# Transformer encoder layer: full and banded attention, output projection, gated feed-forward network

A Trainium2 kernel in Tile, and a series of changes to it. Each change is traced through the code, then its result is given.

The kernel walks 16 tiles of 128 tokens: `prep` splits each input tile into high and low parts and computes its row scale, `proj` multiplies by `w_in`, and `rope` and `heads` produce rotated, transposed queries and keys. Banded attention for a tile is `bmax` (shift), `battn` (scores, exponentials, products), `brec` (reciprocal denominators, spread over rows through DRAM) and `bfin` (the multiply and the store to `OB`). `mix` interleaves these generators with TensorE streams by estimated time, while `chain` keeps its own members in sequence. Full attention runs from `take`, then `outproj`, `ffn_prep`, `gate_up` and `down` finish the layer. Tiles sit in tagged pool slots, and dependencies recorded from each access in code order give the semaphores between engines.

## The inputs

The reference program's inputs, by name, type and shape:

~~~text
x: float32 [1, 2048, 1024]
norm_mix_pre: float32 [1, 1024]
w_in: float32 [1, 1024, 1536]
q_norm_a: float32 [1, 64]
k_norm_a: float32 [1, 64]
sink_b: float32 [1, 8]
group_norm_a: float32 [1, 512]
group_norm_b: float32 [1, 512]
w_out: float32 [1, 1024, 1024]
norm_mix_post: float32 [1, 1024]
norm_ffn_pre: float32 [1, 1024]
w_gate: float32 [1, 1024, 2816]
w_up: float32 [1, 1024, 2816]
w_down: float32 [1, 2816, 1024]
norm_ffn_post: float32 [1, 1024]
~~~

## The kernel

This version passes the check below. Parts that the changes do not touch are left out, as marked.

~~~python
from contextlib import ExitStack
import numpy as np
import concourse.bass as bass
import concourse.tile as tile
from concourse import mybir
from concourse.masks import make_identity
from concourse._compat import with_exitstack
F32 = mybir.dt.float32
F32R = mybir.dt.float32r
AF = mybir.ActivationFunctionType
ALU = mybir.AluOpType
AX = mybir.AxisListType
PSUM = bass.MemoryType.PSUM
DRAM = bass.MemoryType.DRAM
P = 128
S = 2048
D = 1024
NT = S // P
NK = D // P
HD = 64
DFF = 2816
NFF = DFF // P
CH = 512
NCH = S // CH
TPC = CH // P
EPS = 1e-6
SAFE_SCORE = 40.0
BIG = 2.0 ** 40
AHEAD = 3
NPH = 6
NPL = 4
LATE = 3
HP = 0
GAP = 400
GAP2 = 1000
RC = 3
NM = 5
LAG = AHEAD + LATE + RC + NM + 2
POOL_KT = tuple(k for k in range(NT) if k not in (7, 14, 15))
DVE_HI = (2, 6, 10)
PREP_NS = 500
P1W = 16000
XP_NS = 400
MX_NS = 600
TAILW = 30000
EARLY = 4
EARLY_NS = 2000
KV_NS = 3500
ES_ROW = 96
B0 = 432
BLAG = 2
PB = 2
GU_ORDER = (1, 6, 2, 7, 5, 4, 3)
FX_P = (1, 6)
W_BUFS = 5
WD_BUFS = 18
TAIL = 3
XR = 3
E0 = 3
E1 = 12
def f32(ap):
    return ap.bitcast(F32)
def r32(ap):
    return ap.bitcast(F32R)
ROWS = (slice(0, HD), slice(HD, P))
def mix(*streams):
    live = [[0.0, total, gen] for total, gen in streams]
    while live:
        s = min(live, key=lambda e: e[0] / e[1])
        try:
            s[0] += next(s[2])
        except StopIteration:
            live.remove(s)
def chain(*gens):
    for g in gens:
        yield from g
class Layer:
    def __init__(self, ctx, tc, ins, out):
# ... lines 79 to 82 left out
        dram = ctx.enter_context(tc.tile_pool(name="dram", bufs=1, space=DRAM))
        def scratch(name, shape, n):
            return [dram.tile(shape, F32, name=f"{name}{i}") for i in range(n)]
# ... lines 86 to 98 left out
        cp = ctx.enter_context(tc.tile_pool(name="const", bufs=1))
        self.sm = ctx.enter_context(tc.tile_pool(name="small", bufs=3))
        self.ident = cp.tile([P, P], F32, name="ident")
        make_identity(nc, self.ident)
        self.z1 = cp.tile([P, P], F32R, name="z1")
        nc.vector.memset(f32(self.z1)[:, 0:HD], 0.0)
        nc.vector.memset(f32(self.z1)[:, HD:P], 1.0)
        self.ones2 = cp.tile([P, 2], F32, name="ones2")
        nc.vector.memset(self.ones2, 1.0)
        self.mhalf = cp.tile([P, 16], F32, name="mhalf")
        nc.vector.memset(self.mhalf, -0.5)
        self.sink_b = cp.tile([P, 8], F32, name="sink_b")
        self.sink_c = cp.tile([8, 1], F32, name="sink_c")
        self.flag = cp.tile([1, 1], mybir.dt.int32, name="flag")
        self.down_s = cp.tile([P, 1], F32, name="down_s")
        self.up_s = cp.tile([P, 1], F32, name="up_s")
        self.gg = cp.tile([P, 8], F32, name="gg")
        self.gpre = cp.tile([P, NK], F32, name="gpre")
        self.gf = cp.tile([P, NK], F32, name="gf")
    def pool(self, name, bufs=1, side="left", psum=False):
        kw = {"space": PSUM} if psum else {}
        c = ExitStack()
        p = c.enter_context(self.tc.tile_pool(name=name, bufs=bufs, side=side, reuse_waits="tile", **kw))
        return p, c.close
    def load(self, dst, src, eng=None):
        (eng or self.nc.sync).dma_start(out=dst, in_=src)
    def bcast_row(self, dst, src):
        self.load(dst, src.partition_broadcast(P))
    def rsqrt(self, out, ssq, n, w):
        nc = self.nc
        ms = self.sm.tile([P, 16], F32, tag="ms", name="ms")
        nc.vector.tensor_scalar(ms[:, :w], ssq, 1.0 / n, EPS, op0=ALU.mult, op1=ALU.add)
        nc.gpsimd.tensor_tensor(out, ms[:, :w], self.mhalf[:, :w], op=ALU.pow)
    def bank(self, pool, tag, bufs=1):
        return pool.tile([P, 512], F32, tag=tag, bufs=bufs, name=tag)
    def mm_bank(self):
        return self.bank(self.ps, "mm", 3)
    def run(self):
        nc, tc = self.nc, self.tc
        self.ps, close_ps = self.pool("ps", psum=True)
        self.bp, close_b = self.pool("bp", 2)
        ps_p, close_pp = self.pool("ps_p", psum=True, side="right")
        self.ps_p = ps_p
        self.wp, close_wp = self.pool("wp", 2)
# ... lines 143 to 149 left out
        self.b_consts()
        self.load_w_in(2, NK)
        for g in (self.prep(0), self.prep(1)):
            for _ in g:
                pass
        mix((2 * 15552, self.proj((0, 1))), (24000, self.wait(20000, self.prep(2))))
        for t in range(2, NT):
            b = []
            last = t == NT - 1
            if t == 2:
                b += [self.heads(0), self.late_rope(1), self.heads(1)]
            else:
                if t >= 3 and not last:
                    b += [self.battn(t - 3)]
                b += [self.heads(t - 1)]
                if t >= 3 and not last:
                    b += [self.brec(t - 3)]
            b += [self.prep(t + 1)] if t + 1 < NT else []
            if not last:
                b += [self.bmax(t - 2)]
                if t >= 3:
                    b += [self.bfin(t - 3)]
            mix((15552, self.proj((t,))), (P1W, chain(*b)))
        close_wq()
        close_pp()
        close_kv = self.open_kv(False)
        self.load_kv(0)
        mix((9000, chain(self.battn(NT - 4), self.heads(NT - 1), self.brec(NT - 4))),
            (9000, self.wait(EARLY_NS, self.take(EARLY))))
        self.load_kv(NT // 4 - 1)
        close_wp()
        self.ap, close_a = self.pool("ap", 2, side="right")
        tail = chain(*(g for t in range(NT - 3, NT) for g in (self.bmax(t), self.bfin(t - 1), self.battn(t), self.brec(t))),
                     self.bfin(NT - 1))
        mix((TAILW, tail), (36000, self.take(32 + LAG)))
        close_b()
        self.rest(close_a, close_kv, close_ps)
# ... lines 187 to 189 left out
    def general(self):
        self.ps, close_ps = self.pool("ps", psum=True)
        close_kv = self.open_kv(True)
        for q in range(NT // 4):
            self.load_kv(q)
        self.ap, close_a = self.pool("ap", 2, side="right")
        self.shifts()
        for _ in self.take(32 + LAG):
            pass
        self.rest(close_a, close_kv, close_ps)
    def rest(self, close_a, close_kv, close_ps):
        self.op, close_op = self.pool("op", 2)
        self.load_w_out()
        self.ffn_consts(self.op)
        early = {E0 + (i * E1) // 8: i for i in range(8)}
        for t in range(1, NT):
            side = [self.outproj(t - 1)]
            if t in early:
                side.append(self.ffn_prep(early[t], lambda: self.op.tile([P, D], F32, tag="xr", bufs=XR, name="xr"),
                                          lambda: self.bank(self.ps_a, "ow")))
            mix((33000, self.take(32 * t + 32 + LAG)), (11300 + 9 * GAP + 4 * GAP2 + 8 * PREP_NS * (len(side) - 1), chain(*side)))
        for _ in self.take(1 << 30):
            pass
        close_a()
        close_kv()
        close_ps()
        self.wg = self.i["w_gate"].rearrange("(k p) n -> p k n", p=P)
        self.wu = self.i["w_up"].rearrange("(k p) n -> p k n", p=P)
        self.fx, close_fx = self.pool("fx", side="right")
        self.ps_g, close_g = self.pool("ps_g", psum=True)
        self.ngu = 0
        for _ in self.outproj(NT - 1):
            pass
        close_op()
        self.close_pa()
        self.fl, close_fl = self.pool("fl")
        self.ps_h, close_h = self.pool("ps_h", psum=True, side="right")
        self.ffn_consts(self.fl)
        NJ = NFF // 2
        for c in range(2):
            X = {}
            def sweep(c=c, X=X):
                for j in range(NJ):
                    yield from self.gate_up(c, j, X, j == 0)
            if c == 0:
                prep = chain(*(self.ffn_prep(t, self.st, self.gu_bank) for t in range(8, NT)))
                mix((NJ * 56 * 648, sweep()), (8 * 9 * PREP_NS, self.wait(3000, prep)))
            else:
                for _ in sweep():
                    pass
        close_fl()
        close_fx()
        self.fd, close_fd = self.pool("fd", side="right")
        self.gfp = self.fd.tile([P, D], F32, tag="gfp", bufs=1, name="gfp")
        self.bcast_row(self.gfp, self.i["norm_ffn_post"])
        self.down()
        close_fd()
        close_h()
        close_g()
    def wait(self, ns, gen):
        yield ns
        yield from gen
    def small_consts(self):
        nc = self.nc
        gains = self.sm.tile([P, 2, HD], F32, tag="gains", bufs=1, name="gains")
        big = self.sm.tile([P, 4], F32, tag="big", bufs=1, name="big")
        for j, nm in enumerate(("q_norm_a", "k_norm_a")):
            self.bcast_row(gains[:, j], self.i[nm])
        nc.vector.tensor_tensor(gains, gains, gains, op=ALU.mult)
        nc.vector.tensor_reduce(big[:, 0:2], gains, axis=AX.X, op=ALU.max)
        nc.vector.tensor_tensor(big[:, 2:3], big[:, 0:1], big[:, 1:2], op=ALU.mult)
        nc.vector.tensor_scalar(big[:, 3:4], big[:, 2:3], (SAFE_SCORE / 8.0) ** 2, None, op0=ALU.is_gt)
        nc.vector.tensor_copy(self.flag, big[0:1, 3:4])
        nc.vector.tensor_scalar(self.down_s, big[:, 3:4], -1.0, 1.0, op0=ALU.mult, op1=ALU.add)
        nc.vector.tensor_scalar(self.down_s, self.down_s, 1.0 / BIG, None, op0=ALU.max)
        nc.vector.tensor_scalar(self.up_s, big[:, 3:4], BIG, 1.0, op0=ALU.mult, op1=ALU.max)
        self.load(self.gf, self.i["norm_ffn_pre"].rearrange("(k p) -> p k", p=P))
        self.bcast_row(self.sink_b, self.i["sink_b"])
# ... lines 268 to 272 left out
    def b_consts(self):
        nc, bp = self.nc, self.bp
        self.G = self.wp.tile([P, 2, 2, HD], F32, tag="G", bufs=1, name="G")
        for j, nm in enumerate(("q_norm_a", "k_norm_a")):
            self.bcast_row(self.G[:, j, 0, :], self.i[nm])
            self.bcast_row(self.G[:, j, 1, 0:32], self.i[nm][32:64])
            self.bcast_row(self.G[:, j, 1, 32:64], self.i[nm][0:32])
        nc.vector.tensor_scalar(self.G[:, 0], self.G[:, 0], 0.125, self.down_s, op0=ALU.mult, op1=ALU.mult)
        self.band = bp.tile([P, 3 * P], F32, tag="band", bufs=1, name="band")
        nc.gpsimd.memset(self.band, 0.0)
        for cs, sg in ((slice(0, P), 1), (slice(2 * P, 3 * P), -1)):
            nc.gpsimd.affine_select(out=self.band[:, cs], in_=self.band[:, cs], pattern=[[sg, P]],
                                    compare_op=ALU.is_ge, fill=-3.0e38, base=0, channel_multiplier=-sg)
        self.NR = 5
        self.VB = [bp.tile([P, 2, 2, P], F32R, tag=f"VB{r}", bufs=1, name=f"VB{r}") for r in range(self.NR)]
        self.K2B = [bp.tile([HD + 1, 2, P], F32R, tag=f"K2B{r}", bufs=1, name=f"K2B{r}") for r in range(self.NR)]
        for r in range(self.NR):
            nc.gpsimd.memset(f32(self.VB[r])[:, :, 0, HD:], 1.0)
            nc.gpsimd.memset(f32(self.VB[r])[:, :, 1, HD:], 0.0)
            nc.gpsimd.memset(f32(self.K2B[r])[HD:HD + 1], 1.0)
        self.va = [self.wp.tile([P, 2, 192], F32R, tag=f"va{r}", bufs=1, name=f"va{r}") for r in range(1)]
        self.K2A = [self.wp.tile([P, P], F32R, tag=f"K2A{r}", bufs=1, name=f"K2A{r}") for r in range(1)]
        for r in range(1):
            nc.gpsimd.memset(f32(self.va[r])[:, :, P:], 1.0)
        self.K1B, self.RB, self.R2B = {}, {}, {}
    def load_w_in(self, k0, k1):
        nc, wp = self.nc, self.wp
        w_in = self.i["w_in"].rearrange("(k p) n -> p k n", p=P)
        if k0 == 0:
            self.w_hi = self.wq.tile([P, NK, 1536], F32R, tag="w_hi", bufs=1, name="w_hi")
            self.w_lo = self.wq.tile([P, NK, 1536], F32R, tag="w_lo", bufs=1, name="w_lo")
        for k in range(k0, k1):
            for n in range(3):
                raw = self.bp.tile([P, 512], F32, tag=("pf", "ph", "pl")[n], bufs=(2, PB, PB)[n], name="wraw")
                if n < 2:
                    self.load(raw, w_in[:, k, 768 * n:768 * n + 512])
                    outs = [[w[:, k, n * 512:(n + 1) * 512].rearrange("p (q g d) -> p g q d", g=2, d=HD)[:, g]
                             for g in range(2)] for w in (self.w_hi, self.w_lo)]
                    srcs = [raw[:, g * 256:(g + 1) * 256].rearrange("p (q d) -> p q d", d=HD) for g in range(2)]
                else:
                    self.load(raw.rearrange("p (a c) -> p a c", a=2),
                              w_in[:, k].rearrange("p (a c) -> p a c", a=2)[:, :, 512:768])
                    outs = [[w[:, k, 1024:1536]] for w in (self.w_hi, self.w_lo)]
                    srcs = [raw]
                for src, hi, lo in zip(srcs, *outs):
                    nc.scalar.activation(hi, src, AF.Copy, scale=self.gpre[:, k:k + 1])
                    nc.vector.scalar_tensor_tensor(lo, src, self.gpre[:, k:k + 1], f32(hi),
                                                   op0=ALU.mult, op1=ALU.subtract)
    def load_x(self, t):
        if t < NT and t not in self.xts:
            if t == 1:
                x_t = self.wp.tile([P, 2, 640], F32, tag="nat", bufs=1, name="x_t")
                x_t = x_t.rearrange("p a b -> p (a b)")[:, 0:D].rearrange("p (k c) -> p k c", k=NK)
            else:
                x_t = self.wp.tile([P, NK, P], F32, tag="x", bufs=1, name="x_t")
            self.load(x_t, self.i["xt"][t])
            self.xts[t] = x_t
    def prep(self, t):
        nc, wp, sm = self.nc, self.wp, self.sm
        self.load_x(t)
        x_t = self.xts[t]
        tab = wp.tile([P, 4, HD], F32, tag="tab", name="tab")
        self.load(tab, self.i["rope"][t * P:(t + 1) * P])
        hl = []
        for h in range(2):
            xv = x_t[:, 4 * h:4 * h + 4]
            xh = wp.tile([P, 4, P], F32R, tag="xh", bufs=4, name="xh")
            xl = wp.tile([P, 4, P], F32R, tag="xl", bufs=4, name="xl")
            nc.scalar.activation(xh, xv, AF.Copy)
            nc.vector.tensor_tensor(xl, xv, f32(xh), op=ALU.subtract)
            hl.append((xh, xl))
            yield XP_NS
        nc.scalar.activation(x_t, x_t, AF.Square)
        yield XP_NS
        ssq = self.bank(self.ps, "oo", 2) if t == 2 else self.mm_bank()
        for k in range(NK):
            nc.tensor.matmul(ssq[:, 0:2], lhsT=x_t[:, k, :], rhs=self.ones2, start=(k == 0), stop=(k == NK - 1))
        rstd = sm.tile([P, 2], F32, tag="rstd", name="rstd")
        self.rsqrt(rstd[:, 0:1], ssq[:, 0:1], D, 1)
        nc.vector.tensor_scalar(rstd[:, 1:2], rstd[:, 0:1], 0.125, None, op0=ALU.mult)
        TA = wp.tile([P, 2, 2, HD], F32, tag="TA", bufs=2, name="TA")
        nc.gpsimd.tensor_tensor(TA, tab[:, 0:2].unsqueeze(1).broadcast_to([P, 2, 2, HD]), self.G, op=ALU.mult)
        self.pre[t] = (hl, rstd, tab, TA)
        self.load_x(t + 1)
    def proj(self, tiles):
        nc = self.nc
        pq = {}
        for j, t in enumerate(tiles):
            pq[t] = [self.bank(self.ps_p, "pp", 3) if j == 0 else self.mm_bank() for _ in range(3)]
        for k in range(NK):
            for j, (wn, first, last) in enumerate(((0, True, False), (1, False, False), (0, False, True))):
                w = (self.w_hi, self.w_lo)[wn]
                for t in tiles:
                    lhs = self.pre[t][0][k // 4][j // 2][:, k % 4, :]
                    for n in range(3):
                        nc.tensor.matmul(pq[t][n], lhsT=lhs, rhs=w[:, k, n * 512:(n + 1) * 512],
                                         start=(k == 0 and first), stop=(k == NK - 1 and last))
                    yield 648
        for j, t in enumerate(tiles):
            self.evac(t, pq[t])
            if j == 0:
                self.rope(t)
    def evac(self, t, pq):
        nc = self.nc
        rstd = self.pre[t][1]
        nat = self.wp.tile([P, 2, 640], F32, tag="nat", bufs=1, name="nat")
# ... lines 379 to 382 left out
        va = self.va[0]
        vb = self.VB[t % self.NR]
        for j, hi, lo in ((0, va[:, :, HD:P], va[:, :, 0:HD]), (1, vb[:, :, 0, 0:HD], vb[:, :, 1, 0:HD])):
            src = kv[:, j, P:2 * P].rearrange("p (g d) -> p g d", g=2)
            nc.scalar.activation(hi, src, AF.Copy, scale=rstd[:, 0:1])
            nc.vector.scalar_tensor_tensor(lo, src, rstd[:, 0:1], f32(hi), op0=ALU.mult, op1=ALU.subtract)
        self.load(self.VD[t // 4][t % 4], f32(va))
        self.nat[t] = nat
    def late_rope(self, t):
        self.rope(t)
        return
        yield
    def rope(self, t):
# ... lines 396 to 400 left out
        sq = wp.tile([P, 640], F32, tag="rs", bufs=1, name="sq")
        nc.scalar.activation(sq, a, AF.Square)
        ss = sm.tile([P, 10], F32, tag="ss", name="ss")
        nc.vector.tensor_reduce(ss, sq.rearrange("p (h d) -> p h d", d=HD), axis=AX.X, op=ALU.add)
        f = sm.tile([P, 10], F32, tag="f", name="f")
        self.rsqrt(f, ss, HD, 10)
        res = []
        for grp in (1, 0):
            if grp == 0:
                nc.vector.tensor_tensor(a3, a3, f.unsqueeze(2).broadcast_to([P, 10, HD]), op=ALU.mult)
            src = nat[:, grp, :].rearrange("p (h d) -> p h d", d=HD)
            rc = wp.tile([P, 640], F32, tag=f"rc{grp}", bufs=1, name="rc")
            rs = wp.tile([P, 640], F32, tag="rs", bufs=1, name="rs")
            rc3 = rc.rearrange("p (h d) -> p h d", d=HD)
            rs3 = rs.rearrange("p (h d) -> p h d", d=HD)
            if grp == 0:
                parts = ((slice(0, 8), TA[:, 0, 0, :], TA[:, 0, 1, :]), (slice(8, 10), TA[:, 1, 0, :], TA[:, 1, 1, :]))
            else:
                parts = ((slice(0, 10), tab[:, 2, :], tab[:, 3, :]),)
            for hs, C, Sn in parts:
                n = hs.stop - hs.start
                nc.gpsimd.tensor_tensor(rc3[:, hs], src[:, hs], C.unsqueeze(1).broadcast_to([P, n, HD]), op=ALU.mult)
                nc.vector.tensor_tensor(rs3[:, hs, 0:32], src[:, hs, 32:64],
                                        Sn[:, 0:32].unsqueeze(1).broadcast_to([P, n, 32]), op=ALU.mult)
                nc.vector.tensor_tensor(rs3[:, hs, 32:64], src[:, hs, 0:32],
                                        Sn[:, 32:64].unsqueeze(1).broadcast_to([P, n, 32]), op=ALU.mult)
            nc.vector.tensor_tensor(rc, rc, rs, op=ALU.add)
            res.append(rc3)
        self.roped = res[::-1]
    def heads(self, t):
        nc, wp, bp = self.nc, self.wp, self.bp
        ra, rb = self.roped
        RA = wp.tile([P, 2, 512], F32R, tag="RA", bufs=1, name="RA")
        RB = bp.tile([P, 2, 512], F32R, tag="RB", bufs=3, name="RB")
        tk = self.mm_bank()[:, 0:2 * P].rearrange("p (a c) -> p a c", a=2)
        for j, src in ((1, rb), (0, ra)):
            nc.tensor.transpose(out=tk[:, j, :], in_=src[:, 8:10, :].rearrange("p h d -> p (h d)"),
                                identity=self.ident)
        K1A = wp.tile([P, 2, P], F32R, tag="K1A", bufs=1, name="K1A")
        K2A = self.K2A[0]
        k2b = self.K2B[t % self.NR]
        dst = []
        for s in ((t - 4) // 4, t // 4, (t + 4) // 4):
            pos = t - (4 * s - 1)
            if 0 <= s < NT // 4 and 0 <= pos < 6:
                if s not in self.K1B:
                    self.K1B[s] = bp.tile([P, 2, 6 * P], F32R, tag="K1B", bufs=2, name="K1B")
                dst.append(self.K1B[s][:, :, pos * P:(pos + 1) * P])
        for g in range(2):
            for h in range(2):
                for d in dst:
                    nc.scalar.activation(d[ROWS[h], g, :], tk[ROWS[g], 1, :], AF.Copy)
                nc.scalar.activation(K1A[ROWS[h], g, :], tk[ROWS[g], 0, :], AF.Copy)
            nc.vector.tensor_tensor(k2b[0:HD, g, :], tk[ROWS[g], 1, :], f32(dst[0])[ROWS[g], g, :], op=ALU.subtract)
            nc.vector.tensor_tensor(K2A[ROWS[g], :], tk[ROWS[g], 0, :], f32(K1A)[ROWS[g], g, :], op=ALU.subtract)
        self.load(self.K1D[t // 4][t % 4], f32(K1A))
        self.load(self.K2D[t // 4][t % 4], f32(K2A))
        yield 218
        for src, R in ((rb, RB), (ra, RA)):
            tp = self.mm_bank()
            for p in range(4):
                nc.tensor.transpose(out=tp[:, p * P:(p + 1) * P],
                                    in_=src[:, 2 * p:2 * p + 2, :].rearrange("p h d -> p (h d)"), identity=self.ident)
            for g in range(2):
                nc.scalar.activation(R[ROWS[g], g, :], tp[ROWS[g]], AF.Copy)
                nc.vector.tensor_tensor(R[ROWS[1 - g], g, :], tp[ROWS[g]], f32(R)[ROWS[g], g, :], op=ALU.subtract)
            yield 436
        self.load(self.QA[t], f32(RA))
        self.RB[t] = RB
    def kwin(self, t, kb):
        pos = kb - (4 * (t // 4) - 1)
        return self.K1B[t // 4][:, :, pos * P:(pos + 1) * P]
    def bmax(self, t):
        nc, bp, sm = self.nc, self.bp, self.sm
        RB = self.RB[t]
        R2 = bp.tile([ES_ROW + 2, 2, 512], F32R, tag="R2B", bufs=1, name="R2B")
        for g in range(2):
            self.load(f32(R2)[0:HD, g, :], f32(RB)[ROWS[g], g, :])
        self.R2B[t] = R2
        lo = 1 if t == 0 else 0
        hi = 2 if t == NT - 1 else 3
        n = (hi - lo) * P
        s0 = (t % 4 + lo) * P
        seg = self.K1B[t // 4]
        mx = sm.tile([P, 8], F32, tag="mx", name="mx")
        for h in range(8):
            g, p = h // 4, h % 4
            sc = self.mm_bank()
            nc.tensor.matmul(sc[:, 0:n], lhsT=RB[:, g, p * P:(p + 1) * P], rhs=seg[:, g, s0:s0 + n],
                             start=True, stop=True)
            nc.vector.tensor_tensor_reduce(out=sc[:, 0:n], in0=sc[:, 0:n], in1=self.band[:, lo * P:hi * P],
                                           op0=ALU.add, op1=ALU.max, scale=1.0, scalar=-3.0e38,
                                           accum_out=mx[:, h:h + 1])
            yield 163
        nc.vector.tensor_tensor(mx, mx, self.sink_b, op=ALU.max)
        yield MX_NS
        tp = self.mm_bank()
        nc.tensor.transpose(out=tp[0:8, 0:P], in_=mx, identity=self.ident)
        mr = bp.tile([8, P], F32R, tag="mr", bufs=1, name="mr")
        nc.scalar.activation(mr, tp[0:8, 0:P], AF.Copy, scale=-1.0)
        es = bp.tile([8, P], F32, tag="es", bufs=1, name="es")
        nc.scalar.activation(es, f32(mr), AF.Exp, bias=self.sink_c)
        eh = bp.tile([8, 2, P], F32R, tag="eh", bufs=1, name="eh")
        nc.scalar.activation(eh[:, 0, :], es, AF.Copy)
        nc.vector.tensor_tensor(eh[:, 1, :], es, f32(eh)[:, 0, :], op=ALU.subtract)
        self.load(f32(R2)[HD:HD + 1].rearrange("o g (p c) -> o (g p) c", p=4), f32(mr))
        for j in range(2):
            self.load(f32(R2)[ES_ROW + j:ES_ROW + j + 1].rearrange("o g (p c) -> o (g p) c", p=4), f32(eh)[:, j, :])
        yield 109
    def battn(self, t):
        nc, bp = self.nc, self.bp
        RB, R2 = self.RB.pop(t), self.R2B.pop(t)
        kbs = [kb for kb in (t - 1, t, t + 1) if 0 <= kb < NT]
        units = [(g, kb) for g in range(2) for kb in kbs]
        oT = bp.tile([P, 512], F32, tag="oT", bufs=1, name="oT")
        cmp = self.sm.tile([16, HD], F32, tag="cmp", bufs=2, name="cmp")
        rb = bp.tile([P, 512], F32, tag="den", bufs=1, name="rb")
        pend, O = {}, {}
        for u in range(len(units) + BLAG):
            if u < len(units):
                g, kb = units[u]
                sc = self.mm_bank()
                nc.tensor.matmul(sc, lhsT=self.kwin(t, kb)[:, g, :], rhs=RB[:, g, :], start=True, stop=False)
                nc.tensor.matmul(sc, lhsT=self.K2B[kb % self.NR][:, g, :], rhs=R2[0:HD + 1, g, :], start=False, stop=True)
                pf = bp.tile([P, 512], F32, tag="pf", bufs=2, name="pf")
                nc.scalar.activation(pf, sc, AF.Exp)
                if kb != t:
                    sg = 1 if kb > t else -1
                    pv = pf.rearrange("p (h c) -> p h c", h=4)
                    nc.gpsimd.affine_select(out=pv, in_=pv, pattern=[[0, 4], [sg, P]], compare_op=ALU.is_ge,
                                            fill=0.0, base=0, channel_multiplier=-sg)
                ph = bp.tile([P, 512], F32R, tag="ph", bufs=PB, name="ph")
                pl = bp.tile([P, 512], F32R, tag="pl", bufs=PB, name="pl")
                nc.scalar.activation(ph, pf, AF.Copy)
                nc.vector.tensor_tensor(pl, pf, f32(ph), op=ALU.subtract)
                pend[u] = ph, pl
                yield 432 if u >= BLAG else B0
            if u >= BLAG:
                g, kb = units[u - BLAG]
                ph, pl = pend.pop(u - BLAG)
                f, l = kb == kbs[0], kb == kbs[-1]
                if f:
                    O[g] = self.bank(self.ps, "oo", 2)
                V = self.VB[kb % self.NR]
                nc.tensor.matmul(O[g], lhsT=V[:, g, 0, :], rhs=ph, start=f, stop=False)
                nc.tensor.matmul(O[g], lhsT=V[:, g, 1, :], rhs=ph, start=False, stop=False)
                nc.tensor.matmul(O[g], lhsT=V[:, g, 0, :], rhs=pl, start=False, stop=False)
                if l:
                    nc.tensor.matmul(O[g], lhsT=self.z1[ES_ROW:ES_ROW + 2, :], rhs=R2[ES_ROW:ES_ROW + 2, g, :],
                                     start=False, stop=True)
                    self.den_row(rb, O[g], cmp, g)
                    nc.scalar.activation(oT[ROWS[g]], O[g][0:HD], AF.Copy)
                yield 648
        self.bend[t] = oT, cmp, rb
    def brec(self, t):
        oT, cmp, rb = self.bend[t]
        self.recip(cmp, self.RDB[t])
        self.spread(rb, self.RDB[t])
        yield 100
    def bfin(self, t):
        oT, cmp, rb = self.bend.pop(t)
        self.nc.vector.tensor_tensor(oT, oT, rb, op=ALU.mult)
        self.load(self.OB[t], oT)
        yield 100
    def open_kv(self, general):
        self.shifted = general
        self.ps_a, self.close_pa = self.pool("ps_a", psum=True, side="right")
        self.stream = self.attn()
        self.unit = 0
        self.kv, close_kv = self.pool("kv", 2, side="right")
        ap = self.kv
        self.K1 = ap.tile([P, NT, 2, P], F32R, tag="K1", bufs=1, name="K1")
        self.K2 = ap.tile([P, NT, P], F32R, tag="K2", bufs=1, name="K2")
        self.V = ap.tile([P, NT, 2, 192], F32R, tag="V", bufs=1, name="V")
        self.qt, self.fin = {}, {}
        self.nxy, self.ns = 0, 0
        self.kv_done = set()
        self.load_q(0)
        return close_kv
    def load_kv(self, q):
        if q in self.kv_done:
            return
        self.kv_done.add(q)
        ts = slice(4 * q, 4 * q + 4)
        self.load(f32(self.K1)[:, ts], self.K1D[q].rearrange("t p g c -> p t g c"))
        self.load(f32(self.K2)[:, ts], self.K2D[q].rearrange("t p c -> p t c"))
        self.load(f32(self.V)[:, ts], self.VD[q].rearrange("t p g c -> p t g c"))
    def shifts(self):
        nc, ap, sm = self.nc, self.ap, self.sm
        for t in range(NT):
            RA = [self.kv.tile([P, 512], F32R, tag="pha", bufs=NPH, name="RAs") for g in range(2)]
            for g in range(2):
                self.load(f32(RA[g]), self.QA[t][:, g, :])
            mx = sm.tile([P, 8, 4], F32, tag="mx4", name="mx4")
# ... lines 595 to 601 left out
            m1 = sm.tile([P, 8], F32, tag="mx", name="m1")
# ... lines 603 to 605 left out
            mr = self.ap.tile([8, P], F32R, tag="mrs", bufs=1, name="mrs")
# ... lines 607 to 610 left out
        self.ones_row = ap.tile([1, P], F32R, tag="ones_row", bufs=1, name="ones_row")
        nc.vector.memset(f32(self.ones_row), 1.0)
    def load_q(self, t):
        if t >= NT or t in self.qt:
            return
        R1 = self.kv.tile([P, 2, 512], F32R, tag="R1", name="R1")
        self.load(f32(R1), self.QA[t])
        self.qt[t] = R1
        if t > 0 and self.shifted:
            self.load_shift(t)
    def load_shift(self, t):
        self.sh_row[t] = self.ap.tile([1, 2, 512], F32R, tag="shr", name="shr")
        self.load(f32(self.sh_row[t]).rearrange("o g (p c) -> o (g p) c", p=4),
                  self.SH[t].rearrange("(o h) c -> o h c", o=1))
    def s_bank(self, t):
        self.ns += 1
        if t == 0:
            return self.bank(self.ps_a, "ow") if self.ns % 2 == 0 else self.mm_bank()
        return self.bank(self.ps_a, "a1") if self.ns % 4 == 0 else self.mm_bank()
    def xy_banks(self, t):
# ... lines 631 to 636 left out
        return r
    def take(self, stop):
        while self.unit < stop:
            try:
                with self.tc.high_priority(offset=HP):
                    c = next(self.stream)
            except StopIteration:
                return
            yield c
    def den_row(self, rb, src, cmp, g):
        row = rb[HD * g:HD * g + 1]
        self.nc.scalar.activation(row, src[HD:HD + 1], AF.Copy)
        self.load(cmp[8 * g:8 * g + 8], row.rearrange("o (c x) -> o c x", x=HD))
    def recip(self, cmp, scratch):
        self.nc.vector.reciprocal(cmp, cmp)
        self.load(scratch, cmp)
    def spread(self, rb, scratch):
        for g in range(2):
            src = scratch[8 * g:8 * g + 8].rearrange("(o c) x -> o (c x)", o=1)
            self.load(rb[ROWS[g]], src.broadcast_to([HD, 512]))
    def normalize(self, o, den, j):
        cs = slice(j * P, (j + 1) * P)
        self.nc.vector.reciprocal(den[:, cs], den[:, cs])
        self.nc.vector.tensor_tensor(o[:, cs], o[:, cs], den[:, cs], op=ALU.mult)
    def attn(self):
# ... lines 662 to 664 left out
        for u in range(len(units) + AHEAD + LATE + 6):
            self.unit = u
            if u < len(units):
# ... lines 668 to 682 left out
                ph = self.kv.tile([P, 512], F32R, tag="pha", bufs=NPH, name="pha")
                pl = self.kv.tile([P, 512], F32R, tag="pla", bufs=NPL, name="pla")
# ... lines 685 to 689 left out
                if kt in POOL_KT:
# ... lines 691 to 693 left out
                    elif a.dtype == F32R:
                        acc[t, g] = self.kv.tile([P, 512], F32, tag="acc", name="acc")
# ... lines 696 to 700 left out
            if 0 <= u - AHEAD < len(units):
# ... lines 702 to 706 left out
                X, Y = XY[t, g]
# ... lines 708 to 711 left out
                if l:
                    if g == 0:
                        out[t] = (self.ap.tile([P, 512], F32, tag="oa", bufs=2, name="oa"),
                                  self.ap.tile([P, 512], F32, tag="dena", bufs=1, name="dena"),
                                  self.sm.tile([16, HD], F32, tag="cmp", bufs=2, name="cmpa"))
# ... lines 717 to 721 left out
            if u in later:
                t, g = later.pop(u)
                oa, den, cmp = out[t]
                X, Y = XY.pop((t, g))
                a = acc.pop((t, g))
                ah = self.ap.tile([P, 512], F32R, tag="aha", bufs=1, name="aha")
                al = self.ap.tile([P, 512], F32R, tag="ala", bufs=1, name="ala")
# ... lines 729 to 758 left out
    def load_w_out(self):
        nc, op = self.nc, self.op
        self.wo_hi = op.tile([P, 8, D], F32R, tag="wo_hi", bufs=1, name="wo_hi")
        self.wo_lo = op.tile([P, 8, D], F32R, tag="wo_lo", bufs=1, name="wo_lo")
        for j in range(8):
            raw = op.tile([P, D], F32, tag="xr", bufs=XR, name="woraw")
            for h in range(2):
                r0 = 512 * (j // 4) + 256 * h + HD * (j % 4)
                self.load(raw[ROWS[h]], self.i["w_out"][r0:r0 + HD])
            nc.scalar.activation(self.wo_hi[:, j], raw, AF.Copy, scale=self.gg[:, j:j + 1])
            nc.vector.scalar_tensor_tensor(self.wo_lo[:, j], raw, self.gg[:, j:j + 1], f32(self.wo_hi[:, j]),
                                           op0=ALU.mult, op1=ALU.subtract)
    def outproj(self, t):
        nc, op, sm = self.nc, self.op, self.sm
        ob = op.tile([P, 512], F32, tag="ob", bufs=1, name="ob")
        self.load(ob, self.OB[t])
        gs = self.bank(self.ps_a, "ow")
        hl = []
        for j, o in ((1, ob), (0, self.fin.pop(t))):
            h_ = op.tile([P, 512], F32R, tag="oh", name="oh")
            l_ = op.tile([P, 512], F32R, tag="ol", name="ol")
            nc.vector.tensor_copy(h_, o)
            yield GAP
            nc.vector.tensor_tensor(l_, o, f32(h_), op=ALU.subtract)
            yield GAP
            sq = op.tile([P, 512], F32, tag="sqo", bufs=1, name="sqo")
            nc.scalar.activation(sq, o, AF.Square)
            yield GAP
            rd = op.tile([P, P], F32, tag="rd", bufs=1, name="rd")
            nc.vector.tensor_reduce(rd, sq.rearrange("p (h c) -> p c h", h=4), axis=AX.X, op=ALU.add)
            nc.tensor.matmul(gs[:, 2 * j:2 * j + 2], lhsT=rd, rhs=self.ones2, start=True, stop=True)
            hl.append((h_, l_))
            yield 430
        hl = hl[::-1]
        rg = sm.tile([P, 4], F32, tag="rg", name="rg")
        self.rsqrt(rg, gs[:, 0:4], 512, 4)
        mix_ = op.tile([P, D], F32, tag="mix", bufs=1, name="mix")
        for n in range(2):
            cs = slice(n * 512, (n + 1) * 512)
            for j in range(2):
                h_, l_ = hl[j]
                ps = self.bank(self.ps_a, "ow")
                for p in range(4):
                    pc = slice(p * P, (p + 1) * P)
                    k = 4 * j + p
                    nc.tensor.matmul(ps, lhsT=h_[:, pc], rhs=self.wo_hi[:, k, cs], start=(p == 0), stop=False)
                    yield 216
                    nc.tensor.matmul(ps, lhsT=h_[:, pc], rhs=self.wo_lo[:, k, cs], start=False, stop=False)
                    yield 216
                    nc.tensor.matmul(ps, lhsT=l_[:, pc], rhs=self.wo_hi[:, k, cs], start=False, stop=(p == 3))
                    yield 216
                yield GAP2
                if j == 0:
                    nc.scalar.activation(mix_[:, cs], ps, AF.Copy, scale=rg[:, 0:1])
                else:
                    nc.vector.scalar_tensor_tensor(mix_[:, cs], ps, rg[:, 2:3], mix_[:, cs],
                                                   op0=ALU.mult, op1=ALU.add)
                yield GAP
        self.load(self.MX[t], mix_)
    def ffn_consts(self, pool):
        self.gpost = pool.tile([P, D], F32, tag="gpost", bufs=1, name="gpost")
        self.bcast_row(self.gpost, self.i["norm_mix_post"])
    def ffn_prep(self, t, tile, bank):
# ... lines 822 to 828 left out
        s2 = sm.tile([P, 2], F32, tag="s2", name="s2")
        r2 = sm.tile([P, 2], F32, tag="r2", name="r2")
# ... lines 831 to 859 left out
        T = nc.gpsimd.tensor_tensor
# ... lines 861 to 868 left out
    X_SRC = {1: (0, 0), 2: (0, 1), 3: (1, 0), 7: (1, 1), 6: (1, 2), 5: (1, 3), 4: (1, 4)}
    def x_combo(self, c, p):
        nc = self.nc
        pool = self.fx if p in FX_P else self.fl
        xh = pool.tile([P, 4, CH], F32R, tag=f"xh{p}", bufs=1, name=f"xh{p}")
        xl = pool.tile([P, 4, CH], F32R, tag=f"xl{p}", bufs=1, name=f"xl{p}")
# ... lines 875 to 886 left out
    def st(self):
        return self.fl.tile([P, D], F32, tag="st", bufs=4, name="st")
    def w_load(self, w, j):
        nc, fx = self.nc, self.fx
        raw = fx.tile([P, NK, 2 * P], F32, tag="wraw", bufs=2, name="wraw")
        self.load(raw, w[:, :, 2 * P * j:2 * P * (j + 1)])
        A = {(r, s): raw[:, 4 * s:4 * s + 4, r * P:(r + 1) * P] for r in (0, 1) for s in (0, 1)}
        S = {i: fx.tile([P, 4, P], F32, tag=f"s{i}", bufs=1, name=f"s{i}") for i in range(1, 5)}
        self.sums(nc.gpsimd, S, A[0, 0], A[0, 1], A[1, 0], A[1, 1])
        return {1: A[0, 0], 2: A[0, 1], 3: S[4], 4: A[1, 1], 5: S[1], 6: S[2], 7: S[3]}
    def sums(self, eng, S, a11, a12, a21, a22):
        eng.tensor_tensor(S[1], a21, a22, op=ALU.add)
        eng.tensor_tensor(S[2], S[1], a11, op=ALU.subtract)
        eng.tensor_tensor(S[3], a11, a21, op=ALU.subtract)
        eng.tensor_tensor(S[4], a12, S[2], op=ALU.subtract)
    def gate_up(self, c, j, X, fresh):
        nc, fx = self.nc, self.fx
        gate = {}
        for u, w in enumerate((self.wg, self.wu)):
            ops = self.w_load(w, j)
            o = {}
            def sb(name, bufs):
                return fx.tile([P, CH], F32, tag=f"{name}{u}", bufs=bufs, name=name)
# ... lines 910 to 916 left out
            for p in GU_ORDER:
# ... lines 918 to 920 left out
                wh = fx.tile([P, 4, P], F32R, tag="wh", bufs=W_BUFS, name="wh")
                wl = fx.tile([P, 4, P], F32R, tag="wl", bufs=W_BUFS, name="wl")
# ... lines 923 to 953 left out
        S = dict(zip((1, 2, 3, 4), (o["11"], o["12"], o["21"], o["22"])))
# ... lines 955 to 957 left out
    def gu_bank(self):
        self.ngu += 1
        return self.bank(self.ps_g, "gu", 5) if self.ngu % 8 < 5 else self.bank(self.ps_h, "gv", 3)
    NJ = NFF // 2
    B_SRC = {1: (0, 0), 2: (1, 0), 3: (1, 1)}
    def wd_quarter(self, j, r, n):
        st = self.fd.tile([P, CH], F32, tag="wdr", bufs=4, name="wdr")
        f = 2 * j + r
        self.load(st, self.i["w_down"][f * P:(f + 1) * P, n * CH:(n + 1) * CH])
        return st
    def wd_combo(self, p, j):
# ... lines 969 to 971 left out
        elif p == 5:
            src = self.T[j] = fd.tile([P, CH], F32, tag=f"T{j}", bufs=1, name=f"T{j}")
# ... lines 974 to 983 left out
        wh = fd.tile([P, CH], F32R, tag="wdh", bufs=WD_BUFS, name="wdh")
        wl = fd.tile([P, CH], F32R, tag="wdl", bufs=WD_BUFS, name="wdl")
# ... lines 986 to 988 left out
    def a_combo(self, p, c, j):
        nc, fd = self.nc, self.fd
        st = fd.tile([P, CH], F32, tag="ar", bufs=3, name="ar")
        self.load(st, self.AC[c][j][:, p - 1])
        ah = fd.tile([P, CH], F32R, tag="ah", bufs=4, name="ah")
        al = fd.tile([P, CH], F32R, tag="al", bufs=4, name="al")
        nc.scalar.activation(ah, st, AF.Copy)
        nc.vector.tensor_tensor(al, st, f32(ah), op=ALU.subtract)
        return ah, al
    def down_product(self, p, c, W, last=False):
        nc = self.nc
        acc = [self.gu_bank() for _ in range(4)]
# ... lines 1001 to 1016 left out
    def down(self):
        nc, fd = self.nc, self.fd
        self.T, W = {}, {}
        C = [[fd.tile([P, 4, CH], F32, tag=f"C{c}{i}", bufs=1, name=f"C{c}{i}") for i in range(4)] for c in range(2)]
        V = nc.vector.tensor_tensor
        for p in (1, 5, 6, 7, 4):
# ... lines 1023 to 1039 left out
            W = {}
# ... lines 1041 to 1047 left out
        W = {}
# ... lines 1049 to 1054 left out
    def finish(self, t, y0, y1):
        nc, fd, sm = self.nc, self.fd, self.sm
        x_t = fd.tile([P, D], F32, tag="x2", bufs=2, name="x2f")
        self.load(x_t, self.X2[t])
        sq = sm.tile([P, 2], F32, tag="fsq", name="fsq")
        s1 = sm.tile([P, 1], F32, tag="fs1", name="fs1")
        r = sm.tile([P, 1], F32, tag="fr", name="fr")
        for n, y in enumerate((y0, y1)):
            junk = fd.tile([P, CH], F32, tag="junk", bufs=1, name="junkf")
# ... lines 1064 to 1072 left out
def encoder_layer(ctx: ExitStack, tc: tile.TileContext, ins, out):
    Layer(ctx, tc, ins, out).run()
_INS = ["x", "norm_mix_pre", "w_in", "q_norm_a", "k_norm_a", "sink_b", "group_norm_a", "group_norm_b", "w_out",
        "norm_mix_post", "norm_ffn_pre", "w_gate", "w_up", "w_down", "norm_ffn_post"]
def rope_tables():
    rows = S // 64
    row = np.repeat(np.arange(rows, dtype=np.float32), 64)
    col = np.tile(np.arange(64, dtype=np.float32), rows)
# ... lines 1081 to 1090 left out
def kernel(**inputs):
# ... lines 1092 to 1101 left out
    for name in _INS + ["rope", "xt"]:
        a = arrays[f"in_{name}_dram"]
        args[name] = nc.dram_tensor(f"in_{name}_dram", a.shape, mybir.dt.from_np(a.dtype), kind="ExternalInput").ap()
    out = nc.dram_tensor("out_0_dram", (S, D), F32, kind="ExternalOutput").ap()
# ... lines 1106 to 1110 left out
~~~

## The check

Each version is built for the chip and then run in the instruction-level simulator with its race detector on. The run must end, and the outputs must be finite and agree with the reference within bounds. A version can fail by a data race (a PSUM bank conflict among them), a semaphore race, a deadlock, NaN or inf, wrong values, a read of memory that it has not written, or a refusal by the build. The simulator fills memory that was never written with NaN and refuses most reads of bytes that still belong to an earlier tile. Tile gives a tile its slot at its first write; tiles of one tag take their slots in the order in which the code first writes them, while other ready work may be reordered; a deadlock over slots is found when the kernel is built.

## Change 1, to the kernel above

~~~diff
--- before.py
+++ after.py
@@ -167,20 +167,19 @@
             b += [self.prep(t + 1)] if t + 1 < NT else []
             if not last:
                 b += [self.bmax(t - 2)]
-                if t >= 3:
-                    b += [self.bfin(t - 3)]
             mix((15552, self.proj((t,))), (P1W, chain(*b)))
         close_wq()
         close_pp()
         close_kv = self.open_kv(False)
         self.load_kv(0)
-        mix((9000, chain(self.battn(NT - 4), self.heads(NT - 1), self.brec(NT - 4))),
-            (9000, self.wait(EARLY_NS, self.take(EARLY))))
+        b = chain(self.battn(NT - 4), self.bfin(NT - 4), self.bmax(NT - 3), self.battn(NT - 3),
+                  self.heads(NT - 1), self.bfin(NT - 3))
+        mix((24000, b), (24000, self.wait(EARLY_NS, self.take(EARLY))))
         self.load_kv(NT // 4 - 1)
         close_wp()
         self.ap, close_a = self.pool("ap", 2, side="right")
-        tail = chain(*(g for t in range(NT - 3, NT) for g in (self.bmax(t), self.bfin(t - 1), self.battn(t), self.brec(t))),
-                     self.bfin(NT - 1))
+        tail = chain(self.bmax(NT - 2), self.battn(NT - 2), self.bfin(NT - 2),
+                     self.bmax(NT - 1), self.battn(NT - 1), self.bfin(NT - 1))
         mix((TAILW, tail), (36000, self.take(32 + LAG)))
         close_b()
         self.rest(close_a, close_kv, close_ps)
@@ -201,7 +200,7 @@
         self.op, close_op = self.pool("op", 2)
         self.load_w_out()
         self.ffn_consts(self.op)
-        early = {E0 + (i * E1) // 8: i for i in range(8)}
+        early = {6 + (i * 8) // 8: i for i in range(8)}
         for t in range(1, NT):
             side = [self.outproj(t - 1)]
             if t in early:
~~~

The change drops the loop's `bfin` calls, rebuilds the sequence after the loop from `bmax`, `battn`, `bfin` and `heads` with no `brec`, and moves the `early` schedule. Two things are to be checked: whether every `OB[t]` that `outproj` loads has been written by a `bfin(t)`, and whether all rows of `rb` hold the spread reciprocals of the denominators when `bfin` multiplies `oT` by them.

Loop trips `t` = 3 to 14 still run `battn(t - 3)` and `brec(t - 3)`, covering tiles 0 to 11. From the loop to `self.rest(close_a, close_kv, close_ps)`, `bfin` is now called for `NT - 4` to `NT - 1`, tiles 12 to 15. `outproj(0)` in `rest` therefore loads `OB[0]` with no store before it, and `OB[1]` to `OB[11]` are in the same state. This fault is likely met second: in the code `rest` stands after `close_b()` and `bfin(12)` stands before it.

`rb` has tag `den` with `bufs=1`. In `battn(12)` it is written by two `den_row` calls through `row = rb[HD * g:HD * g + 1]`: rows 0 and 64. The full fill is `self.spread(rb, self.RDB[t])` in `brec`, and `self.battn(NT - 4), self.bfin(NT - 4)` puts no `brec(12)` between the two. `bfin(12)` multiplies `oT` by all 128 rows. The other 126 rows of the one slot still hold the bytes of the `rb` from `battn(11)`, filled by `brec(11)`, so the read touches an earlier tile's memory.

Verdict: it reads memory that it has not written, or goes out of bounds.

Result: the version read memory that it had not written, or went out of bounds.

~~~text
RuntimeError: Attempt to read data for sbuf tensor rb_4900 (id: 714) accessed memory that's potentially conflicting with
  - rb_4435 (line 516, id: 652)
~~~

## Change 2, to the kernel above

~~~diff
--- before.py
+++ after.py
@@ -50,6 +50,7 @@
 B0 = 432
 BLAG = 2
 PB = 2
+PF = 2
 GU_ORDER = (1, 6, 2, 7, 5, 4, 3)
 FX_P = (1, 6)
 W_BUFS = 5
@@ -154,33 +155,27 @@
                 pass
         mix((2 * 15552, self.proj((0, 1))), (24000, self.wait(20000, self.prep(2))))
         for t in range(2, NT):
-            b = []
-            last = t == NT - 1
             if t == 2:
-                b += [self.heads(0), self.late_rope(1), self.heads(1)]
+                b = [self.heads(0), self.late_rope(1), self.heads(1), self.bmax(0)]
             else:
-                if t >= 3 and not last:
-                    b += [self.battn(t - 3)]
-                b += [self.heads(t - 1)]
-                if t >= 3 and not last:
-                    b += [self.brec(t - 3)]
-            b += [self.prep(t + 1)] if t + 1 < NT else []
-            if not last:
-                b += [self.bmax(t - 2)]
-                if t >= 3:
-                    b += [self.bfin(t - 3)]
+                b = [self.bfin(t - 3), self.bmax(t - 2)]
+            if t + 1 < NT:
+                b.append(self.prep(t + 1))
+            if t > 2:
+                b.append(self.heads(t - 1))
+            b += [self.battn(t - 2), self.brec(t - 2)]
             mix((15552, self.proj((t,))), (P1W, chain(*b)))
         close_wq()
         close_pp()
         close_kv = self.open_kv(False)
         self.load_kv(0)
-        mix((9000, chain(self.battn(NT - 4), self.heads(NT - 1), self.brec(NT - 4))),
+        mix((12000, chain(self.bfin(NT - 3), self.bmax(NT - 2), self.heads(NT - 1), self.battn(NT - 2),
+                          self.brec(NT - 2))),
             (9000, self.wait(EARLY_NS, self.take(EARLY))))
         self.load_kv(NT // 4 - 1)
         close_wp()
         self.ap, close_a = self.pool("ap", 2, side="right")
-        tail = chain(*(g for t in range(NT - 3, NT) for g in (self.bmax(t), self.bfin(t - 1), self.battn(t), self.brec(t))),
-                     self.bfin(NT - 1))
+        tail = chain(self.bmax(NT - 1), self.bfin(NT - 2), self.battn(NT - 1), self.brec(NT - 1), self.bfin(NT - 1))
         mix((TAILW, tail), (36000, self.take(32 + LAG)))
         close_b()
         self.rest(close_a, close_kv, close_ps)
@@ -283,7 +278,7 @@
         for cs, sg in ((slice(0, P), 1), (slice(2 * P, 3 * P), -1)):
             nc.gpsimd.affine_select(out=self.band[:, cs], in_=self.band[:, cs], pattern=[[sg, P]],
                                     compare_op=ALU.is_ge, fill=-3.0e38, base=0, channel_multiplier=-sg)
-        self.NR = 5
+        self.NR = 4
         self.VB = [bp.tile([P, 2, 2, P], F32R, tag=f"VB{r}", bufs=1, name=f"VB{r}") for r in range(self.NR)]
         self.K2B = [bp.tile([HD + 1, 2, P], F32R, tag=f"K2B{r}", bufs=1, name=f"K2B{r}") for r in range(self.NR)]
         for r in range(self.NR):
@@ -303,7 +298,7 @@
             self.w_lo = self.wq.tile([P, NK, 1536], F32R, tag="w_lo", bufs=1, name="w_lo")
         for k in range(k0, k1):
             for n in range(3):
-                raw = self.bp.tile([P, 512], F32, tag=("pf", "ph", "pl")[n], bufs=(2, PB, PB)[n], name="wraw")
+                raw = self.bp.tile([P, 512], F32, tag=("pf", "ph", "pl")[n], bufs=(PF, PB, PB)[n], name="wraw")
                 if n < 2:
                     self.load(raw, w_in[:, k, 768 * n:768 * n + 512])
                     outs = [[w[:, k, n * 512:(n + 1) * 512].rearrange("p (q g d) -> p g q d", g=2, d=HD)[:, g]
@@ -342,11 +337,13 @@
             nc.vector.tensor_tensor(xl, xv, f32(xh), op=ALU.subtract)
             hl.append((xh, xl))
             yield XP_NS
-        nc.scalar.activation(x_t, x_t, AF.Square)
+        T = nc.gpsimd.tensor_tensor
+        T(x_t, x_t, x_t, op=ALU.mult)
+        for w in (4, 2, 1):
+            T(x_t[:, 0:w], x_t[:, 0:w], x_t[:, w:2 * w], op=ALU.add)
         yield XP_NS
         ssq = self.bank(self.ps, "oo", 2) if t == 2 else self.mm_bank()
-        for k in range(NK):
-            nc.tensor.matmul(ssq[:, 0:2], lhsT=x_t[:, k, :], rhs=self.ones2, start=(k == 0), stop=(k == NK - 1))
+        nc.tensor.matmul(ssq[:, 0:2], lhsT=x_t[:, 0, :], rhs=self.ones2, start=True, stop=True)
         rstd = sm.tile([P, 2], F32, tag="rstd", name="rstd")
         self.rsqrt(rstd[:, 0:1], ssq[:, 0:1], D, 1)
         nc.vector.tensor_scalar(rstd[:, 1:2], rstd[:, 0:1], 0.125, None, op0=ALU.mult)
@@ -431,7 +428,7 @@
         nc, wp, bp = self.nc, self.wp, self.bp
         ra, rb = self.roped
         RA = wp.tile([P, 2, 512], F32R, tag="RA", bufs=1, name="RA")
-        RB = bp.tile([P, 2, 512], F32R, tag="RB", bufs=3, name="RB")
+        RB = bp.tile([P, 2, 512], F32R, tag="RB", bufs=2, name="RB")
         tk = self.mm_bank()[:, 0:2 * P].rearrange("p (a c) -> p a c", a=2)
         for j, src in ((1, rb), (0, ra)):
             nc.tensor.transpose(out=tk[:, j, :], in_=src[:, 8:10, :].rearrange("p h d -> p (h d)"),
@@ -522,7 +519,7 @@
                 sc = self.mm_bank()
                 nc.tensor.matmul(sc, lhsT=self.kwin(t, kb)[:, g, :], rhs=RB[:, g, :], start=True, stop=False)
                 nc.tensor.matmul(sc, lhsT=self.K2B[kb % self.NR][:, g, :], rhs=R2[0:HD + 1, g, :], start=False, stop=True)
-                pf = bp.tile([P, 512], F32, tag="pf", bufs=2, name="pf")
+                pf = bp.tile([P, 512], F32, tag="pf", bufs=PF, name="pf")
                 nc.scalar.activation(pf, sc, AF.Exp)
                 if kb != t:
                     sg = 1 if kb > t else -1
~~~

The change reorders the loop's `bfin`, `bmax`, `heads` and `battn`, shrinks `NR` to 4 and `RB` to two slots, and sums squares on GpSimd before one matmul. Two things are to be checked: whether `VB` and `K2B` entries outlive their last `battn` read in a ring of four, and whether every `K1B` block in the window of `bmax(t)` is written before its matmuls read it.

In step `t`, `evac` writes `self.VB[t % self.NR]`, which with `NR` 4 replaces block t-4. The last reader of that block is `battn(t - 3)`, traced in step t-1, whose `mix` has ended. `battn(t - 2)` in step `t` reads blocks t-3, t-2 and t-1, the other three entries. `heads(t - 1)` replaces block t-5 of `K2B`, last read by `battn(t - 4)` in step t-2. The ring of four suffices.

In step 3 the chain is `bfin(0)`, `bmax(1)`, `prep(4)`, `heads(2)`, `battn(1)`, `brec(1)`. `bmax(1)` has `lo` 0, `hi` 3, `n` 384 and `s0` 128, so `rhs=seg[:, g, s0:s0 + n]` reads columns 128 to 511 of `self.K1B[0]`: positions 1, 2 and 3, blocks 0, 1 and 2. `heads(0)` and `heads(1)` wrote positions 1 and 2 in step 2. Position 3, `2 - (4 * 0 - 1)`, is written by `heads(2)`, two places later in the chain.

A read traced ahead of the first write gets no edge from it. The matmul reads 128 columns, 384 to 511, that nothing has written.

Verdict: it reads memory that it has not written, or goes out of bounds.

Result: the version read memory that it had not written, or went out of bounds.

~~~text
RuntimeError: Attempt to read data for sbuf tensor K1B_730 (id: 99) accessed memory that's partially uninitialized
~~~

## Change 3, to the kernel above

~~~diff
--- before.py
+++ after.py
@@ -342,11 +342,13 @@
             nc.vector.tensor_tensor(xl, xv, f32(xh), op=ALU.subtract)
             hl.append((xh, xl))
             yield XP_NS
-        nc.scalar.activation(x_t, x_t, AF.Square)
+        T = nc.gpsimd.tensor_tensor
+        T(x_t, x_t, x_t, op=ALU.mult)
+        for w in (4, 2, 1):
+            T(x_t[:, 0:w], x_t[:, 0:w], x_t[:, w:2 * w], op=ALU.add)
         yield XP_NS
         ssq = self.bank(self.ps, "oo", 2) if t == 2 else self.mm_bank()
-        for k in range(NK):
-            nc.tensor.matmul(ssq[:, 0:2], lhsT=x_t[:, k, :], rhs=self.ones2, start=(k == 0), stop=(k == NK - 1))
+        nc.tensor.matmul(ssq[:, 0:2], lhsT=x_t[:, 0, :], rhs=self.ones2, start=True, stop=True)
         rstd = sm.tile([P, 2], F32, tag="rstd", name="rstd")
         self.rsqrt(rstd[:, 0:1], ssq[:, 0:1], D, 1)
         nc.vector.tensor_scalar(rstd[:, 1:2], rstd[:, 0:1], 0.125, None, op0=ALU.mult)
~~~

The change squares `x_t` on GpSimd, folds its eight `k` blocks into one by three in-place additions, and replaces eight accumulating matmuls into `ssq` with one. Two things are to be checked: whether `x_t[:, 0]` holds the sum of all eight squared blocks when the matmul reads it, and whether `xh` and `xl` take their values from `x_t` before the squares overwrite it.

`x_t` is `[P, NK, P]` with `NK` 8. After `T(x_t, x_t, x_t, op=ALU.mult)` all eight blocks hold squares. With `w` 4, blocks 0 to 3 each gain the block four higher; with `w` 2, block 0 holds 0, 4, 2, 6 and block 1 holds 1, 5, 3, 7; with `w` 1, block 0 holds all eight. Each addition's output coincides with its first input and is disjoint from its second.

Every addition stays within its partition. The Trainium skill's "GPSIMD Engine Reference" gives core k partitions 16k to 16k+15 of every instruction and its warning about consecutive Pool instructions concerns partitions that a different core wrote; what orders the additions here is that each reads blocks that the instruction before wrote, so it depends on it. The matmul reads block 0 after the last addition through a tracked dependency, and `ones2` sums the 128 partitions with `start=True, stop=True`, giving the same total.

`xh` and `xl` read `xv = x_t[:, 4 * h:4 * h + 4]` for both `h` before the multiply is traced, so its overwrite waits on those ScalarE and VectorE reads. The next input is a new tile, and the slot of `x_t` is released only after all its accessors, the matmul among them, so the next input cannot replace block 0 early.

Verdict: it passes the check.

Result: the version passed the check.

## Change 4, on top of change 3

~~~diff
--- before.py
+++ after.py
@@ -167,20 +167,19 @@
             b += [self.prep(t + 1)] if t + 1 < NT else []
             if not last:
                 b += [self.bmax(t - 2)]
-                if t >= 3:
-                    b += [self.bfin(t - 3)]
             mix((15552, self.proj((t,))), (P1W, chain(*b)))
         close_wq()
         close_pp()
         close_kv = self.open_kv(False)
         self.load_kv(0)
-        mix((9000, chain(self.battn(NT - 4), self.heads(NT - 1), self.brec(NT - 4))),
-            (9000, self.wait(EARLY_NS, self.take(EARLY))))
+        b = chain(self.battn(NT - 4), self.bfin(NT - 4), self.bmax(NT - 3), self.battn(NT - 3),
+                  self.heads(NT - 1), self.bfin(NT - 3))
+        mix((24000, b), (24000, self.wait(EARLY_NS, self.take(EARLY))))
         self.load_kv(NT // 4 - 1)
         close_wp()
         self.ap, close_a = self.pool("ap", 2, side="right")
-        tail = chain(*(g for t in range(NT - 3, NT) for g in (self.bmax(t), self.bfin(t - 1), self.battn(t), self.brec(t))),
-                     self.bfin(NT - 1))
+        tail = chain(self.bmax(NT - 2), self.battn(NT - 2), self.bfin(NT - 2),
+                     self.bmax(NT - 1), self.battn(NT - 1), self.bfin(NT - 1))
         mix((TAILW, tail), (36000, self.take(32 + LAG)))
         close_b()
         self.rest(close_a, close_kv, close_ps)
@@ -201,7 +200,7 @@
         self.op, close_op = self.pool("op", 2)
         self.load_w_out()
         self.ffn_consts(self.op)
-        early = {E0 + (i * E1) // 8: i for i in range(8)}
+        early = {6 + (i * 8) // 8: i for i in range(8)}
         for t in range(1, NT):
             side = [self.outproj(t - 1)]
             if t in early:
@@ -342,8 +341,8 @@
             nc.vector.tensor_tensor(xl, xv, f32(xh), op=ALU.subtract)
             hl.append((xh, xl))
             yield XP_NS
-        T = nc.gpsimd.tensor_tensor
-        T(x_t, x_t, x_t, op=ALU.mult)
+        nc.scalar.activation(x_t, x_t, AF.Square)
+        T = nc.vector.tensor_tensor
         for w in (4, 2, 1):
             T(x_t[:, 0:w], x_t[:, 0:w], x_t[:, w:2 * w], op=ALU.add)
         yield XP_NS
~~~

The change drops the loop's `bfin` calls, rebuilds the later sequence without `brec`, shifts `early`, and moves the squaring in `prep` to ScalarE and the folding to VectorE. Two things are to be checked: whether `rb` holds spread reciprocals in every row that `bfin` reads, and whether each `OB[t]` is stored by some `bfin(t)` before `outproj(t)` loads it.

The loop's last `brec` is at `t` = 14, `brec(11)`. After the loop the chain begins `self.battn(NT - 4), self.bfin(NT - 4)`. In `battn(12)`, `den_row` copies the denominators into `rb[HD * g:HD * g + 1]`, one row for each `g`: rows 0 and 64. These are raw sums; `recip` and `spread` for this tile belong to `brec(12)`, which the sequence no longer holds.

`bfin(12)` then runs `tensor_tensor(oT, oT, rb, op=ALU.mult)` over 128 rows. Tag `den` has `bufs=1`, so the new `rb` occupies the slot that `brec(11)` filled completely, and 126 of its rows are still the earlier tile's bytes. The read breaks there; without that refusal, those rows of tile 12 would be scaled by tile 11's reciprocals.

`OB` has a second fault. `bfin` remains for tiles 12 to 15, while `outproj` in `rest` starts at `OB[0]`, and twelve entries have no store by their loads. In the code `rest` stands after `close_b()`, so `bfin(12)` is likely met first. The new `Square` and additions in `prep` keep their code order on `x_t` and are harmless.

Verdict: it reads memory that it has not written, or goes out of bounds.

Result: the version read memory that it had not written, or went out of bounds.

~~~text
RuntimeError: Attempt to read data for sbuf tensor rb_4836 (id: 714) accessed memory that's potentially conflicting with
  - rb_4375 (line 518, id: 652)
~~~

## Change 5, on top of change 3

~~~diff
--- before.py
+++ after.py
@@ -342,8 +342,8 @@
             nc.vector.tensor_tensor(xl, xv, f32(xh), op=ALU.subtract)
             hl.append((xh, xl))
             yield XP_NS
-        T = nc.gpsimd.tensor_tensor
-        T(x_t, x_t, x_t, op=ALU.mult)
+        nc.scalar.activation(x_t, x_t, AF.Square)
+        T = nc.vector.tensor_tensor
         for w in (4, 2, 1):
             T(x_t[:, 0:w], x_t[:, 0:w], x_t[:, w:2 * w], op=ALU.add)
         yield XP_NS
~~~

The change moves the squaring of `x_t` in `prep` from GpSimd to a ScalarE `Square` activation and the three folding additions to VectorE. Two things are to be checked: whether the `Square` write to `x_t` is ordered after the reads that make `xh` and `xl` and before the first addition, and whether each in-place addition reads only blocks that already hold their full partial sums.

For `h` 0 and 1, ScalarE reads `xv` to make `xh` and VectorE reads `xv` to make `xl`; together these cover blocks 0 to 7 of `x_t`. `nc.scalar.activation(x_t, x_t, AF.Square)` is traced after all four reads and overwrites the same bytes, so the recorded write-after-read dependencies hold it behind VectorE's subtractions as well as ScalarE's copies. The first addition reads what `Square` wrote and waits for it across engines.

The additions use `w` 4, 2, 1. Blocks 4 to 7 are squares when added to 0 to 3; blocks 2 and 3 hold two squares each when added to 0 and 1; block 1 holds four when added to block 0, which then has eight. Each addition reads blocks that the one before wrote, so it depends on it; the Trainium skill's "VectorE: DVE Perf Modes" says that the drain between two ops does not make such a same-engine read safe and that a semaphore does, and that dependency supplies it. The page also bars `tensor_tensor` from 2-port modes, so no half-way second stream disturbs the in-place output. Both inputs start at partition 0, in one quadrant. The matmul reads block 0 afterwards.

Verdict: it passes the check.

Result: the version passed the check.
